# A change to a kernel

A Trainium2 kernel in Tile. Each change is traced through the code before it is run; then its result is given, and at the end why.

## The inputs

From the reference program:

~~~python
D_MODEL = 1024
BATCH = 1
SEQ = 128
DEPTH = 2
DEC_BATCH = 1
DEC_SEQ = 512
PAST_LEN = 128
GRID_W = 64
HEAD_DIM = 64
GROUP_W = D_MODEL // 4
N_HEADS_GRP = GROUP_W // HEAD_DIM
DA_SUB = HEAD_DIM // 2
CONV_K = 3
MLA_Q_RANK = 256
MLA_KV_RANK = 128
MLA_NOPE = 64
MLA_ROPE = 32
MLA_V = 64
MLA_SCALE = (MLA_NOPE + MLA_ROPE) ** -0.5
NA_WIN_H = 8
NA_WIN_W = 16
NA_COL_BLOCK = 16
NA_BAND_W = 2 * NA_WIN_W
ROPE_BASE = 10000.0
Q_BLOCK = 128
EPS = 1e-6
NEG_INF = -1e30
IN_SIZES = (GROUP_W,) * 8 + (MLA_Q_RANK, MLA_KV_RANK, MLA_ROPE, GROUP_W) + (GROUP_W,) * 4
D_IN = sum(IN_SIZES)
kernel_name = 'hybrid_parallel_groups_flow_step'
_drawn_inputs = setup_inputs
def setup_inputs(seed: int = 0) -> dict:
    key = jax.random.key(seed)
    ks = jax.random.split(key, 24)
    H = N_HEADS_GRP
    def nrm(k, shape, s):
        return jax.random.normal(k, shape, jnp.float32) * s
    return {
        'x_prompt': nrm(ks[0], (BATCH, SEQ, D_MODEL), 1.0),
        'x_sample': nrm(ks[1], (DEC_BATCH, DEC_SEQ, D_MODEL), 1.0),
        'cache_a_k': nrm(ks[2], (DEC_BATCH, DEPTH, PAST_LEN, H, HEAD_DIM), 1.0),
        'cache_a_v': nrm(ks[3], (DEC_BATCH, DEPTH, PAST_LEN, H, HEAD_DIM), 1.0),
        'cache_c_kv': nrm(ks[4], (DEC_BATCH, DEPTH, PAST_LEN, MLA_KV_RANK), 1.0),
        'cache_c_kpe': nrm(ks[5], (DEC_BATCH, DEPTH, PAST_LEN, MLA_ROPE), 1.0),
        'cache_d_k': nrm(ks[6], (DEC_BATCH, DEPTH, PAST_LEN, H, HEAD_DIM), 1.0),
        'cache_d_v': nrm(ks[7], (DEC_BATCH, DEPTH, PAST_LEN, H, HEAD_DIM), 1.0),
        'c': nrm(ks[8], (DEC_BATCH, D_MODEL), 1.0),
        'c_ctx': nrm(ks[9], (D_MODEL,), 1.0),
        'ada_w': nrm(ks[10], (DEPTH, D_MODEL, 3 * D_MODEL), 0.5 * D_MODEL ** -0.5),
        'ada_b': nrm(ks[11], (DEPTH, 3 * D_MODEL), 0.01),
        'norm_g': 1.0 + nrm(ks[12], (DEPTH, D_MODEL), 0.05),
        'w_in': nrm(ks[13], (DEPTH, D_MODEL, D_IN), D_MODEL ** -0.5),
        'da_lambda': nrm(ks[14], (DEPTH, 4, DA_SUB), 0.1),
        'da_subln_g': 1.0 + nrm(ks[15], (DEPTH, HEAD_DIM), 0.05),
        'conv_w': nrm(ks[16], (DEPTH, CONV_K, GROUP_W), CONV_K ** -0.5),
        'mla_q_norm_g': 1.0 + nrm(ks[17], (DEPTH, MLA_Q_RANK), 0.05),
        'mla_w_uq': nrm(ks[18], (DEPTH, MLA_Q_RANK, H * (MLA_NOPE + MLA_ROPE)), MLA_Q_RANK ** -0.5),
        'mla_kv_norm_g': 1.0 + nrm(ks[19], (DEPTH, MLA_KV_RANK), 0.05),
        'mla_w_ukv': nrm(ks[20], (DEPTH, MLA_KV_RANK, H * (MLA_NOPE + MLA_V)), MLA_KV_RANK ** -0.5),
        'na_rpb': nrm(ks[21], (DEPTH, H, 2 * NA_WIN_H - 1, 2 * NA_WIN_W - 1), 0.1),
        'w_out': nrm(ks[22], (DEPTH, D_MODEL, D_MODEL), D_MODEL ** -0.5),
        'final_norm_g': 1.0 + nrm(ks[23], (D_MODEL,), 0.05),
    }
def setup_inputs(seed=0):
    import zlib
    import numpy as np
    out = dict(_drawn_inputs(seed))
    spreads = {}
    factors = {'cache_a_k': 3.368,
     'cache_a_v': 3.11,
     'cache_c_kv': 8.0,
     'cache_c_kpe': 8.0,
     'cache_d_k': 6.331,
     'cache_d_v': 5.354,
     'ada_b': 4.071,
     'da_lambda': 4.115,
     'da_subln_g': 8.0,
     'mla_q_norm_g': 8.0,
     'mla_w_uq': 3.275,
     'na_rpb': 64.0}
    for name, (base, spread) in spreads.items():
        noise = np.random.default_rng([zlib.crc32(name.encode()), seed]).standard_normal(out[name].shape)
        drawn = base * np.exp(spread * noise) if base else spread * noise
        out[name] = __import__('jax').numpy.asarray(drawn.astype(out[name].dtype))
    for name, factor in factors.items():
        out[name] = (out[name] * factor).astype(out[name].dtype)
    return out
~~~

## The kernel

This version passes the check below. Parts that the changes do not touch are left out, as marked.

~~~python
# ... lines 1 to 4 stand in the diff
import concourse.tile as tile
import concourse.bacc as bacc
from concourse import mybir
from concourse._compat import with_exitstack
from concourse.bass_utils import run_bass_kernel_spmd
F32 = mybir.dt.float32
F32R = mybir.dt.float32r
AF = mybir.ActivationFunctionType
OP = mybir.AluOpType
AX = mybir.AxisListType
# ... lines 15 to 21 stand in the diff
H = 4
EPS = 1e-6
NEG = -1e30
# ... lines 25 to 29 left out
C_W = 928
BIAS_OFF = (0, 384, 896, 1408)
BIAS_W = 1792
def pieces():
    out, off = {}, 0
    for name, n, kk in TM_CHUNKS:
        out[name] = []
        for i in range(8 // kk):
            out[name].append((off, kk, n))
            off += 128 * kk * n
    for name in FM_TILES:
        out[name] = [(off, 8, 128)]
# ... lines 42 to 115 stand in the diff
    def wpiece(l, name, idx):
        off, kk, n = PIECES[name][idx]
# ... lines 118 to 128 stand in the diff
        return v(hi), v(lo)
    def ada(l, groups):
# ... lines 131 to 145 stand in the diff
            for j in range(4):
                src = pb[:, 32 * j:32 * j + 2]
                if g < 4:
                    fb = 2 * g + j // 2
                    if j % 2 == 0:
                        V.tensor_scalar(modB[:, l, fb], src, sp[:, l, fb:fb + 1], None, op0=OP.add)
# ... lines 152 to 154 left out
                else:
                    fb = 4 * (g - 4) + j
                    V.tensor_scalar(modG[:, l, fb], src, sp[:, l, 16 + fb:17 + fb], None, op0=OP.add)
    def rms_rows(xv):
        acc = t640("acc")
        for kt in range(8):
            if kt == 0:
                S.activation(acc[:, :NT], xv[:, kt], AF.Square)
            else:
                sq = t640("sq")
                S.activation(sq[:, :NT], xv[:, kt], AF.Square)
                V.tensor_add(acc[:, :NT], acc[:, :NT], sq[:, :NT])
# ... lines 167 to 173 stand in the diff
        return rstd
    def h_stage(l, xv):
        rstd = rms_rows(xv)
        for kt in range(8):
            xr = t640("xr")
            V.tensor_mul(xr[:, :NT], xv[:, kt], rstd)
# ... lines 180 to 187 stand in the diff
        a01, a23, a4 = sctile(), sctile(), mmtile()
        accs = [a01[:, 0, :n], a01[:, 1, :n], a23[:, 0, :n], a23[:, 1, :n], a4[:, :n]]
        kt = 0
        for idx, (_, kk, _) in enumerate(PIECES[name]):
            wh, wl = wpiece(l, name, idx)
# ... lines 193 to 200 left out
    def tm_seq(l, name, evac):
        w = [wpiece(l, name, p) for p in range(2)]
        for t in range(5):
            acc = mmtile()
# ... lines 205 to 211 left out
    def fm_mm(wh, wl, evac):
        for hf in range(2):
            acc = mmtile()
# ... lines 215 to 220 left out
    def rope_tile(x, t, n):
        tmp = t640("ropet")
# ... lines 223 to 231 left out
        V.tensor_add(x, x, tmp[:, :32 * n])
    def stack_t(dst, views, m):
        pt = ttile().bitcast(F32R)
        for n, v in enumerate(views):
# ... lines 236 to 248 stand in the diff
    QT = (0, 1, 2, 3, 4)
    KT = (0, 1, 2, 3, 5, 4)
    def softmax(pv, src, scale, negscale):
        mx = small(1)
        V.tensor_reduce(mx, src, AX.XY if len(src.shape) == 3 else AX.X, OP.max)
        nb = small(1)
        V.tensor_scalar(nb, mx, negscale, None, op0=OP.mult)
        sm = small(1)
# ... lines 257 to 263 stand in the diff
    def t_split(blocks):
        pt = ttile()
# ... lines 266 to 277 stand in the diff
        nq = len(plist)
        w = 128 * nq
        po = ttile()
        per = 4 // nq
        done = 0
        for g in range(0, len(kidx), per):
            ks = kidx[g:g + per]
            hi, lo = t_split([p[:, (g + a) * 128:(g + a + 1) * 128] for a in range(len(ks)) for p in plist])
            for a, k in enumerate(ks):
                PE.matmul(po[:, :w], vs[:, k], hi[:, a * w:(a + 1) * w], start=(done == 0), stop=False)
                done += 1
                PE.matmul(po[:, :w], vs[:, k], lo[:, a * w:(a + 1) * w], start=False,
                          stop=(done == len(kidx)))
        av_evac(po, dst, 0, w)
    def gate_y(b, o_sb):
        V.tensor_mul(yt[:, b], yt[:, b], o_sb)
# ... lines 294 to 345 stand in the diff
            S.activation(sq[:, :, :, 32:64], qv, AF.Copy)
            V.tensor_sub(sq[:, :, :, 64:96], qv, sq[:, :, :, 0:32].bitcast(F32))
# ... lines 348 to 355 stand in the diff
            vs = vsplit(ast[:, :, 512 + 64 * h:576 + 64 * h])
            def unit(t, lat):
                pp, sums = [], []
                sm2 = small(2)
                for m in range(2):
                    sc = sctile()
                    q = qs[0:96, m, 128 * t:128 * t + 128]
                    p = t640("p")
                    if lat:
# ... lines 365 to 367 left out
                        src, pv, w = sc[:, :, :320], p[:, :NT].rearrange("p (h c) -> p h c", h=2), NT
                    else:
                        PE.matmul(sc[:, 0, :128], q, ks[0:96, m, 640:768], start=True, stop=True)
                        src, pv, w = sc[:, 0, :128], p[:, :128], 128
# ... lines 372 to 383 left out
            if h % 2:
                sqr = t640("osq")
                S.activation(sqr[:, :NT], osb, AF.Square)
                rst = t640("orst")
                for hf in range(2):
                    c = slice(hf * 320, (hf + 1) * 320)
                    pm = mmtile()
                    PE.matmul(pm[:, :320], bones, sqr[:, c], start=True, stop=True)
                    S.activation(rst[:, c], pm[:, :320], AF.Ln, bias=epst, scale=1.0 / 64)
# ... lines 393 to 411 stand in the diff
            blocks = []
            if t < 5:
# ... lines 414 to 420 stand in the diff
            PE.matmul(pk, hi[:, 0:128], ukl, start=False, stop=False)
            PE.matmul(pk, lo[:, 0:128], ukh, start=False, stop=True)
            evac_copy(cst[:, t, 416:928], pk)
            if t < 5:
                pq = ttile()
                for k in range(2):
                    c = slice(128 + 128 * k, 256 + 128 * k)
                    PE.matmul(pq[:, :384], hi[:, c], uqh[k], start=(k == 0), stop=False)
                    PE.matmul(pq[:, :384], hi[:, c], uql[k], start=False, stop=False)
                    PE.matmul(pq[:, :384], lo[:, c], uqh[k], start=False, stop=(k == 1))
# ... lines 431 to 437 stand in the diff
                evac_copy(yt[:, b, c], acc)
            fm_mm(wh, wl, ev_z)
        ytf = yt.rearrange("p b n -> p (b n)")
        S.activation(ytf, ytf, AF.Silu)
# ... lines 442 to 455 stand in the diff
            q3 = None
# ... lines 457 to 477 stand in the diff
            vs = vsplit(cst[:, :, 480 + 128 * h:544 + 128 * h])
            def unit(t, lat):
                sc = sctile()
                p = t640("p")
                qc = slice(128 * t, 128 * t + 128)
                for dst_, kc in (((sc[:, 0, :320], slice(0, 320)), (sc[:, 1, :320], slice(320, 640)))
# ... lines 484 to 487 left out
                if lat:
                    src, pv, w = sc[:, :, :320], p[:, :NT].rearrange("p (h c) -> p h c", h=2), NT
                else:
                    src, pv, w = sc[:, 0, :128], p[:, :128], 128
                s = softmax(pv, src, scc, -scc)
                r = small(1)
                V.reciprocal(r, s)
                V.tensor_scalar(p[:, :w], p[:, :w], r, None, op0=OP.mult)
                return p
            for qp in range(2):
                pl = [unit(2 * qp + a, True) for a in range(2)]
                av(vs, pl, (0, 1, 2, 3, 5), osb[hb:hb + 64, qp * 256:(qp + 1) * 256])
# ... lines 500 to 529 stand in the diff
                n = kc[1] - kc[0]
                qc = slice(128 * q, 128 * q + 128)
                PE.matmul(sc[:, 0, n0:n0 + n], qs[:, 0, qc], ks[:, 0, kc[0]:kc[1]], start=True, stop=False)
                PE.matmul(sc[:, 0, n0:n0 + n], qs[0:64, 1, qc], ks[0:64, 0, kc[0]:kc[1]],
# ... lines 534 to 536 left out
            for j in range(4):
                sc = sctile()
# ... lines 539 to 542 left out
                mx, nb, sm, r = small(1), small(1), small(1), small(1)
# ... lines 544 to 551 left out
            first = True
            for group in (((5, (0, 1, 2, 3)),), ((1, (0, 1, 2)),), ((2, (1, 2, 3)),),
# ... lines 554 to 556 left out
                hi, lo = t_split(blocks)
# ... lines 558 to 579 left out
        for f in range(2):
# ... lines 581 to 608 left out
            def ev_b(hf, c, acc):
                V.tensor_mul(cv_[:, c], acc, cv_[:, c])
            fm_mm(wh, wl, ev_b)
            gate_y(2 + f, cv_[:, :NT])
        if l == 0:
# ... lines 614 to 641 stand in the diff
    c[0:64, 128:192] = 1.0
    c[64:128, 192:256] = 1.0
    inv = (1.0 / (10000.0 ** (np.arange(0, 16, 2, dtype=np.float32) / np.float32(16)))).astype(np.float32)
    t = np.arange(LAT)
    ar = (t % ROWS).astype(np.float32)[:, None] * inv
    ac = (t // ROWS).astype(np.float32)[:, None] * inv
# ... lines 648 to 652 left out
def bias_layout(rpb):
# ... lines 654 to 658 left out
    for j, (lo, hi) in enumerate(((0, 256), (0, 384), (128, 512), (256, 512))):
        key = np.arange(lo, hi)
# ... lines 661 to 676 left out
    cv = np.stack([f["c"][0], f["c_ctx"]], axis=1)
# ... lines 678 to 683 left out
    sm = np.zeros((L, 128, 64), np.float32)
# ... lines 685 to 695 left out
    sizes = (256,) * 8 + (256, 128, 32, 256) + (256,) * 4
# ... lines 697 to 709 left out
        kt = 0
# ... lines 711 to 715 left out
    uq = f["mla_w_uq"].reshape(L, 2, 128, H, 96)
    uq = np.concatenate([uq[..., :64].reshape(L, 2, 128, 256), uq[..., 64:].reshape(L, 2, 128, 128)], axis=-1)
# ... lines 718 to 725 left out
    ins = {k: nc.dram_tensor(k, v.shape, F32, kind="ExternalInput").ap() for k, v in a.items()}
    shapes = {"yt": (8, 128, NT), "sak": (L, 128, 256), "sav": (L, 128, 256), "sckv": (L, 128, 128),
              "skpe": (L, 128, 32), "sdk": (L, 128, 256), "sdv": (L, 128, 256)}
    outs = {k: nc.dram_tensor(k, s, F32, kind="ExternalOutput").ap() for k, s in shapes.items()}
# ... lines 730 to 740 left out
~~~

## The check

Each version is built for the chip and then run in the instruction-level simulator with its race detector on. The run must end, and the outputs must be finite and agree with the reference within bounds. A version can fail by a data race, a semaphore race, a deadlock, NaN or inf, wrong values, a read of memory that it has not written, or a refusal by the build. The simulator fills memory that was never written with NaN and refuses most reads of bytes that still belong to an earlier tile. Tile gives a tile its slot at its first write; tiles of one tag take their slots in the order in which the code first writes them, while other ready work may be reordered; a deadlock over slots is found when the kernel is built.

## Change 1, to the kernel above

~~~diff
--- before.py
+++ after.py
@@ -1,4 +1,5 @@
 import math
+import re
 from contextlib import ExitStack
 import numpy as np
 import concourse.bass as bass
@@ -15,7 +16,7 @@
 PSUM = bass.MemoryType.PSUM
 DRAM = bass.MemoryType.DRAM
 L = 2
-TCKW = dict(schedule_with_timeline_sim=True)
+TCKW = {}
 D = 1024
 NT = 640
 LAT = 512
@@ -42,74 +43,319 @@
         off += 128 * 8 * 128
     return out, off
 PIECES, W_TOTAL = pieces()
+class View:
+    def __init__(self, root, chain, p, idx):
+        self.root, self.chain, self.p, self.idx = root, chain, p, idx
+    @property
+    def shape(self):
+        return (self.p[1] - self.p[0],) + self.idx.shape
+    def _then(self, step, p, idx):
+        return View(self.root, self.chain + (step,), p, idx)
+    def __getitem__(self, key):
+        k = key if isinstance(key, tuple) else (key,)
+        a = k[0]
+        p0, p1 = self.p
+        if isinstance(a, int):
+            p, idx = (p0 + a, p0 + a + 1), self.idx
+        else:
+            lo, hi, _ = a.indices(p1 - p0)
+            p, idx = (p0 + lo, p0 + hi), self.idx[k[1:]]
+        return self._then(("get", key), p, idx)
+    def rearrange(self, pattern, **sizes):
+        left, right = (re.findall(r"\([^)]*\)|\S+", x) for x in pattern.split("->"))
+        idx = self.idx
+        if left[0] == right[0]:
+            left, right = left[1:], right[1:]
+            dims = []
+            for token, n in zip(left, idx.shape):
+                names = token.strip("()").split()
+                known = [sizes.get(x) for x in names]
+                rest = n
+                for x in known:
+                    rest = rest // x if x else rest
+                dims += [(x, y or rest) for x, y in zip(names, known)]
+            order = [x for token in right for x in token.strip("()").split()]
+            names = [x for x, _ in dims]
+            idx = idx.reshape([y for _, y in dims]).transpose([names.index(x) for x in order])
+            size = dict(dims)
+            idx = idx.reshape([math.prod(size[x] for x in t.strip("()").split()) for t in right])
+        return self._then(("rearrange", pattern, sizes), self.p, idx)
+    def to_broadcast(self, shape):
+        return self._then(("broadcast", shape), self.p, np.broadcast_to(self.idx, tuple(shape)[1:]))
+    def bitcast(self, dtype):
+        return self._then(("bitcast", dtype), self.p, self.idx)
+    @property
+    def dtype(self):
+        return next((s[1] for s in reversed(self.chain) if s[0] == "bitcast"), self.root.dtype)
+    def box(self):
+        lo, hi = int(self.idx.min()), int(self.idx.max()) + 1
+        if self.root.space == "psum":
+            return (0, 128, lo // 512 * 512, -(-hi // 512) * 512)
+        return (*self.p, lo, hi)
+    def real(self):
+        ap = self.root.tile
+        for step in self.chain:
+            if step[0] == "get":
+                ap = ap[step[1]]
+            elif step[0] == "rearrange":
+                ap = ap.rearrange(step[1], **step[2])
+            elif step[0] == "broadcast":
+                ap = ap.to_broadcast(step[1])
+            else:
+                ap = ap.bitcast(step[1])
+        return ap
+class Planned(View):
+    def __init__(self, shape, dtype, tag, bufs, space):
+        self._dtype, self.tag, self.bufs, self.space = dtype, tag, bufs, space
+        self.full = tuple(shape)
+        n = math.prod(shape[1:])
+        super().__init__(self, (), (0, shape[0]), np.arange(n, dtype=np.int32).reshape(shape[1:]))
+        self.tile, self.left, self.ops, self.writes, self.reads = None, 0, [], [], []
+    @property
+    def dtype(self):
+        return self._dtype
+class Op:
+    __slots__ = ("n", "calls", "deps", "order", "prio", "cost", "tiles", "start", "end", "left",
+                 "users", "allocs", "engine")
+class Plan:
+    SAME, CROSS = 60, 200
+    def __init__(self):
+        self.ops, self.tags, self.offset = [], {}, 0
+    def tile(self, shape, dtype, name="t", tag=None, bufs=1, space="sbuf"):
+        t = Planned(shape, dtype, tag or name, bufs, space)
+        self.tags.setdefault(t.tag, []).append(t)
+        return t
+    def engine(self, *names):
+        plan = self
+        class Proxy:
+            def __getattr__(self, method):
+                return lambda *a, **k: plan.add({e: (method, a, k) for e in names})
+        return Proxy()
+    def add(self, calls):
+        op = Op()
+        op.n, op.calls, op.prio = len(self.ops), calls, len(self.ops) + self.offset
+        op.cost = {e: self.price(e, *c) for e, c in calls.items()}
+        method, args, kw = next(iter(calls.values()))
+        outs = [args[0]] + ([kw["accum_out"]] if kw.get("accum_out") is not None else [])
+        ins = [x for x in (*args[1:], *kw.values()) if isinstance(x, View) and x is not kw.get("accum_out")]
+        deps, tiles = set(), []
+        for v in ins:
+            if isinstance(v, View):
+                b = v.box()
+                deps.update(o for o, x in v.root.writes if _meet(b, x))
+        for v in outs:
+            if isinstance(v, View):
+                b = v.box()
+                r = v.root
+                deps.update(o for o, x in r.writes if _meet(b, x))
+                deps.update(o for o, x in r.reads if _meet(b, x))
+        for v in outs:
+            if isinstance(v, View):
+                b = v.box()
+                r = v.root
+                r.writes = [w for w in r.writes if not _inside(w[1], b)] + [(op.n, b)]
+                r.reads = [w for w in r.reads if not _inside(w[1], b)]
+                tiles.append(r)
+        for v in ins:
+            v.root.reads.append((op.n, v.box()))
+            tiles.append(v.root)
+        op.tiles = list(dict.fromkeys(tiles))
+        for t in op.tiles:
+            t.ops.append(op.n)
+        op.deps, op.order, op.allocs = deps, set(), []
+        self.ops.append(op)
+    @staticmethod
+    def price(engine, method, args, kw):
+        size = lambda v: v.idx.size if isinstance(v, View) else 1
+        views = [x for x in (*args, *kw.values()) if isinstance(x, View)]
+        psum = any(v.root.space == "psum" for v in views)
+        n = max(size(v) for v in views)
+        if engine == "PE":
+            if method == "transpose":
+                return 56 if args[1].dtype == F32R else 107
+            m, n = size(args[1]), size(args[2])
+            if args[1].dtype == F32R:
+                return max(n / 2.4, 107 * m / 128)
+            return n * 0.7 if m <= 32 else max(4 * n / 2.4, 214)
+        if engine == "ACT":
+            n = size(args[1])
+            aps = sum(isinstance(kw.get(x), View) for x in ("bias", "scale"))
+            return n / 1.2 + (51 if psum else 93) + 93 * aps + (93 if kw.get("accum_out") is not None else 0)
+        if engine == "DVE":
+            if method == "reciprocal":
+                return 8.3 * n + 70
+            fast = method in ("tensor_copy", "tensor_scalar", "memset") and not psum
+            return n * (0.52 if fast else 1.04) + 70
+        if engine == "SP":
+            return 60
+        return 2.2 * n + 100
+    def link(self):
+        for ts in self.tags.values():
+            ts.sort(key=lambda t: t.ops[0])
+            for k, t in enumerate(ts):
+                first = self.ops[t.ops[0]]
+                first.allocs.append(t)
+                t.left = len(t.ops)
+                if k:
+                    first.order.add(ts[k - 1].ops[0])
+        for op in self.ops:
+            op.deps.discard(op.n)
+            op.order.discard(op.n)
+            op.order -= op.deps
+    def schedule(self):
+        self.link()
+        ops = self.ops
+        engines = sorted({e for o in ops for e in o.calls})
+        ready = {e: [] for e in engines}
+        free = dict.fromkeys(engines, 0.0)
+        slots = {tag: [0.0] * ts[0].bufs for tag, ts in self.tags.items()}
+        waiting = []
+        dma = 0.0
+        for o in ops:
+            o.users, o.left, o.engine = [], len(o.deps) + len(o.order), None
+        for o in ops:
+            for d in o.deps:
+                ops[d].users.append(o)
+            for d in o.order:
+                ops[d].users.append(o)
+        def push(o):
+            if any(not slots[t.tag] for t in o.allocs):
+                waiting.append(o)
+                return
+            r0 = max([min(slots[t.tag]) for t in o.allocs] + [ops[d].start for d in o.order] + [0.0])
+            for e in o.calls:
+                r = r0 + (self.CROSS if o.allocs and r0 else 0.0)
+                for d in o.deps:
+                    x = ops[d]
+                    lag = 0 if e == "PE" and x.engine == "PE" else self.SAME if x.engine == e else self.CROSS
+                    r = max(r, x.end + lag)
+                ready[e].append((r, o))
+        for o in ops:
+            if not o.left:
+                push(o)
+        out = []
+        while len(out) < len(ops):
+            best = None
+            for e in engines:
+                if ready[e]:
+                    t0 = free[e]
+                    r, o = min(ready[e], key=lambda w: (max(w[0], t0), w[1].prio))
+                    if best is None or max(r, t0) < best[0]:
+                        best = (max(r, t0), e, o)
+            if not best:
+                print(len(out),len(ops))
+                for w in waiting: print('wait',w.n,next(iter(w.calls.values()))[0],[(t.tag,len(slots[t.tag])) for t in w.allocs])
+                nd=sorted([o for o in ops if o.left and o.engine is None],key=lambda o:o.n)[:3]
+                for w in nd: print(w.n,next(iter(w.calls.values()))[0],w.left,[ (d,ops[d].engine) for d in w.deps if not ops[d].engine],[(d) for d in w.order if not ops[d].engine])
+                for tag,ts in self.tags.items():
+                    if not slots[tag] and ts[-1].left==len(ts[-1].ops) : print(tag,[(k,t.left,[n for n in t.ops if not ops[n].engine][:4]) for k,t in enumerate(ts) if 0<t.left<len(t.ops)])
+            assert best, "no instruction can be issued"
+            start, e, o = best
+            for x in o.calls:
+                ready[x] = [w for w in ready[x] if w[1] is not o]
+            o.engine, o.start = e, start
+            free[e] = start + o.cost[e]
+            o.end = free[e]
+            if e == "SP":
+                v = next(x for x in o.calls[e][1] if isinstance(x, View))
+                took = (v.p[1] - v.p[0]) * v.idx.size * 4 / 300.0
+                dma = max(dma, start + 600) + max(took, 450)
+                o.end = dma + 1500
+            out.append(o)
+            for t in o.allocs:
+                slots[t.tag].remove(min(slots[t.tag]))
+            for u in o.users:
+                u.left -= 1
+                if not u.left:
+                    push(u)
+            for t in o.tiles:
+                t.left -= 1
+                if not t.left:
+                    slots[t.tag].append(max(ops[n].end for n in t.ops))
+                    again, waiting[:] = waiting[:], []
+                    for w in again:
+                        push(w)
+        self.makespan = max(o.end for o in ops)
+        return out
+    def emit(self, engines, pools):
+        live = {}
+        for op in self.schedule():
+            for t in op.tiles:
+                if t.tile is None:
+                    t.tile = pools[t.space].tile(list(t.full), t.dtype, name="t", tag=t.tag, bufs=t.bufs)
+            method, args, kw = op.calls[op.engine]
+            fix = lambda x: x.real() if isinstance(x, View) else x
+            getattr(engines[op.engine], method)(*[fix(x) for x in args], **{k: fix(x) for k, x in kw.items()})
+def _meet(a, b):
+    return a[0] < b[1] and b[0] < a[1] and a[2] < b[3] and b[2] < a[3]
+def _inside(a, b):
+    return b[0] <= a[0] and a[1] <= b[1] and b[2] <= a[2] and a[3] <= b[3]
 @with_exitstack
 def body(ctx: ExitStack, tc: tile.TileContext, i, o):
     nc = tc.nc
-    V, S, G, PE = nc.vector, nc.scalar, nc.gpsimd, nc.tensor
-    cp = ctx.enter_context(tc.tile_pool(name="cp", bufs=1))
-    wk = ctx.enter_context(tc.tile_pool(name="wk", bufs=2))
-    ps = ctx.enter_context(tc.tile_pool(name="ps", bufs=2, space=PSUM))
-    dr = ctx.enter_context(tc.tile_pool(name="dr", bufs=1, space=DRAM))
+    pools = {"sbuf": ctx.enter_context(tc.tile_pool(name="sb", bufs=1)),
+             "psum": ctx.enter_context(tc.tile_pool(name="ps", bufs=1, space=PSUM)),
+             "dram": ctx.enter_context(tc.tile_pool(name="dr", bufs=1, space=DRAM))}
+    R = Plan()
+    V, S, PE, SP, EV = R.engine("DVE"), R.engine("ACT"), R.engine("PE"), R.engine("SP"), None
     def mmtile():
-        return ps.tile([128, 512], F32, name="mm", tag="mm")
+        return R.tile([128, 512], F32, tag="mm", bufs=2, space="psum")
     def ttile():
-        return ps.tile([128, 512], F32, name="pt", tag="pt")
+        return R.tile([128, 512], F32, tag="pt", bufs=2, space="psum")
     def sctile():
-        return ps.tile([128, 2, 512], F32, name="sc", tag="sc")
+        return R.tile([128, 2, 512], F32, tag="sc", bufs=2, space="psum")
     def t640(name):
-        return wk.tile([128, 660], F32, name=name, tag="t640", bufs=6)
-    small_n = [0]
+        return R.tile([128, 660], F32, tag="t640", bufs=6)
     def small(n):
-        small_n[0] += 1
-        return wk.tile([128, n], F32, name="sm", tag=f"sm{n}", bufs=6)
-    ident = cp.tile([128, 128], F32, name="ident")
-    nc.sync.dma_start(ident, i["consts"][:, 0:128])
-    ones = cp.tile([128, 128], F32, name="ones")
+        return R.tile([128, n], F32, tag=f"sm{n}", bufs=6)
+    ident = R.tile([128, 128], F32, name="ident")
+    SP.dma_start(ident, i["consts"][:, 0:128])
+    ones = R.tile([128, 128], F32, name="ones")
     V.memset(ones, 1.0)
-    bones = cp.tile([128, 128], F32, name="bones")
-    nc.sync.dma_start(bones, i["consts"][:, 128:256])
-    rope = cp.tile([128, 4, 64], F32, name="rope")
-    nc.sync.dma_start(rope, i["consts"][:, 256:512].rearrange("p (t c) -> p t c", t=4))
-    identr = cp.tile([128, 128], F32R, name="identr")
+    bones = R.tile([128, 128], F32, name="bones")
+    SP.dma_start(bones, i["consts"][:, 128:256])
+    rope = R.tile([128, 4, 64], F32, name="rope")
+    SP.dma_start(rope, i["consts"][:, 256:512].rearrange("p (t c) -> p t c", t=4))
+    identr = R.tile([128, 128], F32R, name="identr")
     V.tensor_copy(identr, ident)
-    sp = cp.tile([128, L, 64], F32, name="sp")
-    nc.sync.dma_start(sp, i["small"].rearrange("l p c -> p l c"))
-    fg = cp.tile([128, 8], F32, name="fg")
-    nc.sync.dma_start(fg, i["finalg"])
-    kvg = cp.tile([128, L, 128], F32, name="kvg")
-    nc.sync.dma_start(kvg, i["kvg"].rearrange("l c -> (l c)").partition_broadcast(128)
+    sp = R.tile([128, L, 64], F32, name="sp")
+    SP.dma_start(sp, i["small"].rearrange("l p c -> p l c"))
+    fg = R.tile([128, 8], F32, name="fg")
+    SP.dma_start(fg, i["finalg"])
+    kvg = R.tile([128, L, 128], F32, name="kvg")
+    SP.dma_start(kvg, i["kvg"].rearrange("l c -> (l c)").partition_broadcast(128)
                       .rearrange("p (l c) -> p l c", l=L))
-    epst = cp.tile([128, 1], F32, name="epst")
+    epst = R.tile([128, 1], F32, name="epst")
     V.memset(epst, EPS)
-    lamt = cp.tile([128, L, 4, 32], F32, name="lamt")
-    nc.sync.dma_start(lamt, i["lam"].rearrange("l a c -> (l a c)").partition_broadcast(128)
+    lamt = R.tile([128, L, 4, 32], F32, name="lamt")
+    SP.dma_start(lamt, i["lam"].rearrange("l a c -> (l a c)").partition_broadcast(128)
                       .rearrange("p (l a c) -> p l a c", l=L, a=4))
-    cs = cp.tile([128, 8, 32], F32, name="cs")
+    cs = R.tile([128, 8, 32], F32, name="cs")
     V.memset(cs, 0.0)
-    cv = cp.tile([128, 8, 2], F32, name="cv")
-    nc.sync.dma_start(cv, i["cvec"])
+    cv = R.tile([128, 8, 2], F32, name="cv")
+    SP.dma_start(cv, i["cvec"])
     S.activation(cs[:, :, 0:2], cv, AF.Silu)
-    neglam = cp.tile([128, L], F32, name="neglam")
-    lprod = cp.tile([128, L, 2, 32], F32, name="lprod")
-    lsum = cp.tile([128, L, 2], F32, name="lsum")
+    neglam = R.tile([128, L], F32, name="neglam")
+    lprod = R.tile([128, L, 2, 32], F32, name="lprod")
+    lsum = R.tile([128, L, 2], F32, name="lsum")
     for l in range(L):
         V.tensor_mul(lprod[:, l], lamt[:, l, 0:4:2, :], lamt[:, l, 1:4:2, :])
     V.tensor_reduce(lsum, lprod, AX.X, OP.add)
     S.activation(lsum, lsum, AF.Exp)
     V.tensor_sub(neglam, lsum[:, :, 1], lsum[:, :, 0])
-    ga = cp.tile([128, L], F32, name="ga")
+    ga = R.tile([128, L], F32, name="ga")
     for l in range(L):
         li = 0.8 - 0.6 * math.exp(-0.3 * l)
         V.tensor_scalar(neglam[:, l:l + 1], neglam[:, l:l + 1], -li, None, op0=OP.add)
         V.tensor_scalar(ga[:, l:l + 1], sp[:, l, 32:33], 1.0 - li, None, op0=OP.mult)
-    modA = cp.tile([128, L, 8, 2], F32, name="modA")
-    modB = cp.tile([128, L, 8, 2], F32, name="modB")
-    modG = cp.tile([128, L, 8, 2], F32, name="modG")
-    b1 = cp.tile([128, L, 8], F32, name="b1")
+    modA = R.tile([128, L, 8, 2], F32, name="modA")
+    modB = R.tile([128, L, 8, 2], F32, name="modB")
+    modG = R.tile([128, L, 8, 2], F32, name="modG")
+    b1 = R.tile([128, L, 8], F32, name="b1")
     V.tensor_scalar(b1, sp[:, :, 8:16], 1.0, None, op0=OP.add)
     hh = [None] * 8
     hl = [None] * 8
-    xdram = dr.tile([8, 128, NT], F32, name="xdram")
+    xdram = R.tile([8, 128, NT], F32, name="xdram", space="dram")
     def split(hi, lo, src, bits):
         S.activation(hi, src, AF.Copy)
         V.tensor_sub(lo, src, bits(hi))
@@ -118,11 +364,11 @@
         src = i["win"][l, off:off + 128 * kk * n].rearrange("(p c) -> p c", p=128)
         return wsplit(src, kk, n)
     def wsplit(src, kk, n):
-        raw = wk.tile([128, 1024], F32, name="wraw", tag="wraw", bufs=2)
-        hi = wk.tile([128, 1024], F32R, name="whi", tag="whi", bufs=2)
-        lo = wk.tile([128, 1024], F32R, name="wlo", tag="wlo", bufs=2)
+        raw = R.tile([128, 1024], F32, name="wraw", tag="wraw", bufs=2)
+        hi = R.tile([128, 1024], F32R, name="whi", tag="whi", bufs=2)
+        lo = R.tile([128, 1024], F32R, name="wlo", tag="wlo", bufs=2)
         m = kk * n
-        nc.sync.dma_start(raw[:, :m], src)
+        SP.dma_start(raw[:, :m], src)
         S.activation(hi[:, :m], raw[:, :m], AF.Copy)
         V.tensor_sub(lo[:, :m], raw[:, :m], hi[:, :m].bitcast(F32))
         v = lambda t: t[:, :m].rearrange("p (k n) -> p k n", k=kk)
@@ -131,15 +377,15 @@
         for g in groups:
             pa = ttile()
             for pc in range(4):
-                raw = wk.tile([128, 1024], F32, name="wraw", tag="wraw", bufs=2)
-                nc.sync.dma_start(raw, i["adaw"][l, g, pc].rearrange("p a b -> p (a b)"))
+                raw = R.tile([128, 1024], F32, name="wraw", tag="wraw", bufs=2)
+                SP.dma_start(raw, i["adaw"][l, g, pc].rearrange("p a b -> p (a b)"))
                 for kk in range(2):
                     kt = 2 * pc + kk
                     for j in range(4):
                         PE.matmul(pa[32 * j:32 * j + 32, 0:128], cs[:, kt, :],
                                   raw[:, kk * 512 + j * 128:kk * 512 + (j + 1) * 128],
                                   start=(kt == 0), stop=(kt == 7))
-            sb = wk.tile([128, 128], F32, name="adasb", bufs=1)
+            sb = R.tile([128, 128], F32, name="adasb", bufs=1)
             S.activation(sb, pa[:, 0:128], AF.Copy)
             pb = ttile()
             PE.transpose(pb[:, 0:128], sb, ident)
@@ -167,7 +413,7 @@
         pst = sctile()
         for hf in range(2):
             PE.matmul(pst[:, hf, :320], ones, acc[:, hf * 320:(hf + 1) * 320], start=True, stop=True)
-        rstd = wk.tile([128, NT], F32, name="rstd", bufs=1)
+        rstd = R.tile([128, NT], F32, name="rstd", bufs=1)
         rv = rstd.rearrange("p (h c) -> p h c", h=2)
         S.activation(rv, pst[:, :, :320], AF.Ln, bias=epst, scale=1.0 / D)
         S.activation(rstd, rstd, AF.Exp, scale=-0.5)
@@ -180,8 +426,8 @@
             for s, c0, c1 in ((0, 0, LAT), (1, LAT, NT)):
                 S.activation(xr[:, c0:c1], xr[:, c0:c1], AF.Identity,
                              bias=modB[:, l, kt, s:s + 1], scale=modA[:, l, kt, s:s + 1])
-            hh[kt] = cp.tile([128, NT], F32R, name="hh", tag=f"hh{kt}")
-            hl[kt] = cp.tile([128, NT], F32R, name="hl", tag=f"hl{kt}")
+            hh[kt] = R.tile([128, NT], F32R, name="hh", tag=f"hh{kt}")
+            hl[kt] = R.tile([128, NT], F32R, name="hl", tag=f"hl{kt}")
             split(hh[kt], hl[kt], xr[:, :NT], lambda t: t.bitcast(F32))
     def tm_chunk(l, name):
         n = PIECES[name][0][2]
@@ -236,13 +482,9 @@
             PE.transpose(pt[:m, n * 128:(n + 1) * 128], v, identr)
         w = 128 * len(views)
         return pt[:m, :w].bitcast(F32)
-    ev = [0]
-    def evac_copy(dst, src):
-        ev[0] += 1
-        if ev[0] % 2:
-            S.activation(dst, src, AF.Copy)
-        else:
-            V.tensor_copy(dst, src)
+    def evac_copy(dst, src, scale=1.0):
+        R.add({"ACT": ("activation", (dst, src, AF.Copy), {"scale": scale}),
+               "DVE": ("tensor_scalar", (dst, src, scale, None), {"op0": OP.mult})})
     def build_stack(dst, view, m, tiles):
         evac_copy(dst[:m, 0:512], stack_t(dst, [view(t) for t in tiles[:4]], m))
         evac_copy(dst[:m, 512:128 * len(tiles)], stack_t(dst, [view(t) for t in tiles[4:]], m))
@@ -257,7 +499,7 @@
         S.activation(pv, src, AF.Exp, bias=nb, scale=scale, accum_out=sm)
         return sm
     def vsplit(src):
-        vs = wk.tile([128, 6, 128], F32R, name="vs", tag="vs", bufs=2)
+        vs = R.tile([128, 6, 128], F32R, name="vs", tag="vs", bufs=2)
         S.activation(vs[:, :, 0:64], src, AF.Copy)
         V.tensor_sub(vs[:, :, 64:128], src, vs[:, :, 0:64].bitcast(F32))
         return vs
@@ -266,12 +508,12 @@
         for n, b in enumerate(blocks):
             PE.transpose(pt[:, n * 128:(n + 1) * 128], b, ident)
         w = 128 * len(blocks)
-        hi = wk.tile([128, 512], F32R, name="thi", tag="thi", bufs=3)
-        lo = wk.tile([128, 512], F32R, name="tlo", tag="tlo", bufs=3)
+        hi = R.tile([128, 512], F32R, name="thi", tag="thi", bufs=3)
+        lo = R.tile([128, 512], F32R, name="tlo", tag="tlo", bufs=3)
         split(hi[:, :w], lo[:, :w], pt[:, :w], lambda t: t.bitcast(F32))
         return hi, lo
     def av_evac(po, dst, hb, n):
-        tmp = wk.tile([64, 512], F32, name="avt", tag="avt", bufs=1)
+        tmp = R.tile([64, 512], F32, name="avt", tag="avt", bufs=1)
         S.activation(tmp[:, :n], po[64:128, :n], AF.Copy)
         V.tensor_add(dst, po[0:64, :n], tmp[:, :n])
     def av(vs, plist, kidx, dst):
@@ -294,52 +536,52 @@
     x_cur = None
     for l in range(L):
         if l == 0:
-            cst = cp.tile([128, 6 * C_W], F32, name="cst", tag="cst")
+            cst = R.tile([128, 6 * C_W], F32, name="cst", tag="cst")
             x_cur = cst[:, :8 * NT].rearrange("p (k n) -> p k n", k=8)
             for kt in range(8):
-                nc.sync.dma_start(x_cur[:, kt], i["xt"][kt])
+                SP.dma_start(x_cur[:, kt], i["xt"][kt])
             ada(0, range(4))
         h_stage(l, x_cur)
         xsrc = i["xt"] if l == 0 else xdram
-        ast = cp.tile([128, 6, 768], F32, name="ast", tag="adst")
-        nc.sync.dma_start(ast[:, 5, 256:512], i["cak"][l])
-        nc.sync.dma_start(ast[:, 5, 512:768], i["cav"][l])
+        ast = R.tile([128, 6, 768], F32, name="ast", tag="adst")
+        SP.dma_start(ast[:, 5, 256:512], i["cak"][l])
+        SP.dma_start(ast[:, 5, 512:768], i["cav"][l])
         accs = tm_chunk(l, "a")
         for t in range(5):
             evac_copy(ast[:, t, 0:512], accs[t])
         for t in range(4):
             rope_tile(ast[:, t, 0:512], t, 16)
-        nc.sync.dma_start(o["sak"][l], ast[:, 4, 256:512])
+        SP.dma_start(o["sak"][l], ast[:, 4, 256:512])
         accs = tm_chunk(l, "av")
         for t in range(5):
             evac_copy(ast[:, t, 512:768], accs[t])
-        nc.sync.dma_start(o["sav"][l], ast[:, 4, 512:768])
-        cstt = cp.tile([128, 6 * C_W], F32, name="cst", tag="cst")
+        SP.dma_start(o["sav"][l], ast[:, 4, 512:768])
+        cstt = R.tile([128, 6 * C_W], F32, name="cst", tag="cst")
         cst = cstt.rearrange("p (t c) -> p t c", t=6)
         R0 = 416
-        nc.sync.dma_start(cst[:, 5, R0 + 256:R0 + 384], i["cckv"][l])
-        nc.sync.dma_start(cst[:, 5, 384:416], i["ckpe"][l])
+        SP.dma_start(cst[:, 5, R0 + 256:R0 + 384], i["cckv"][l])
+        SP.dma_start(cst[:, 5, 384:416], i["ckpe"][l])
         accs = tm_chunk(l, "c")
-        ss = wk.tile([128, 2, 5], F32, name="css", bufs=1)
+        ss = R.tile([128, 2, 5], F32, name="css", bufs=1)
         junk = t640("junk")
         for t in range(5):
             S.activation(junk[:, 0:256], accs[t][:, 0:256], AF.Square, accum_out=ss[:, 0, t:t + 1])
             S.activation(junk[:, 256:384], accs[t][:, 256:384], AF.Square, accum_out=ss[:, 1, t:t + 1])
             V.tensor_copy(cst[:, t, R0:R0 + 384], accs[t][:, 0:384])
             V.tensor_copy(cst[:, t, 384:416], accs[t][:, 384:416])
-        rs = wk.tile([128, 2, 5], F32, name="crs", bufs=1)
+        rs = R.tile([128, 2, 5], F32, name="crs", bufs=1)
         S.activation(rs[:, 0], ss[:, 0], AF.Ln, bias=epst, scale=1.0 / 256)
         S.activation(rs[:, 1], ss[:, 1], AF.Ln, bias=epst, scale=1.0 / 128)
         S.activation(rs, rs, AF.Exp, scale=-0.5)
-        nc.sync.dma_start(o["skpe"][l], cst[:, 4, 384:416])
+        SP.dma_start(o["skpe"][l], cst[:, 4, 384:416])
         sca = 32 ** -0.5
         oa = []
         for h in range(H):
             hb = 64 * (h % 2)
             if h % 2 == 0:
-                osb = wk.tile([128, NT], F32, name="osb", tag="osb", bufs=2)
-            sq = wk.tile([128, 5, 2, 96], F32R, name="sq", tag="sqt", bufs=1)
-            sk = wk.tile([128, 6, 2, 96], F32R, name="sk", tag="skt", bufs=1)
+                osb = R.tile([128, NT], F32, name="osb", tag="osb", bufs=2)
+            sq = R.tile([128, 5, 2, 96], F32R, name="sq", tag="sqt", bufs=1)
+            sk = R.tile([128, 6, 2, 96], F32R, name="sk", tag="skt", bufs=1)
             qv = ast[:, 0:5, 64 * h:64 * h + 64].rearrange("p t (m c) -> p t m c", m=2)
             kv = ast[:, 0:6, 256 + 64 * h:320 + 64 * h].rearrange("p t (m c) -> p t m c", m=2)
             S.activation(sq[:, :, :, 0:32], qv, AF.Copy)
@@ -348,8 +590,8 @@
             S.activation(sk[:, :, :, 0:32], kv, AF.Copy)
             S.activation(sk[:, :, :, 64:96], kv, AF.Copy)
             V.tensor_sub(sk[:, :, :, 32:64], kv, sk[:, :, :, 0:32].bitcast(F32))
-            qs = wk.tile([128, 2, NT], F32R, name="qs", tag="qs", bufs=2)
-            ks = wk.tile([128, 2, 768], F32R, name="ks", tag="ks", bufs=2)
+            qs = R.tile([128, 2, NT], F32R, name="qs", tag="qs", bufs=2)
+            ks = R.tile([128, 2, 768], F32R, name="ks", tag="ks", bufs=2)
             for m in range(2):
                 build_stack(qs[:, m], lambda t: sq[:, t, m], 96, QT)
                 build_stack(ks[:, m], lambda t: sk[:, t, m], 96, KT)
@@ -393,19 +635,19 @@
                 S.activation(rst[:, :NT], rst[:, :NT], AF.Exp, scale=-0.5)
                 V.scalar_tensor_tensor(osb, osb, ga[:, l:l + 1], rst[:, :NT], op0=OP.mult, op1=OP.mult)
                 oa.append(osb)
-        craw = wk.tile([128, 1024], F32, name="wraw", tag="wraw", bufs=2)
-        nc.sync.dma_start(craw[:, 0:768], i["wuq"][l])
-        uq = wk.tile([128, 2, 2, 384], F32R, name="uq", tag="bias", bufs=1)
+        craw = R.tile([128, 1024], F32, name="wraw", tag="wraw", bufs=2)
+        SP.dma_start(craw[:, 0:768], i["wuq"][l])
+        uq = R.tile([128, 2, 2, 384], F32R, name="uq", tag="bias", bufs=1)
         uqh = [uq[:, 0, k] for k in range(2)]
         uql = [uq[:, 1, k] for k in range(2)]
         for k in range(2):
             v = craw[:, k * 384:(k + 1) * 384]
             V.tensor_scalar(v, v, sp[:, l, 40 + k:41 + k], None, op0=OP.mult)
             split(uqh[k], uql[k], v, lambda t: t.bitcast(F32))
-        craw = wk.tile([128, 1024], F32, name="wraw", tag="wraw", bufs=2)
-        nc.sync.dma_start(craw[:, 0:512], i["wukv"][l])
-        ukh = wk.tile([128, 512], F32R, name="ukh", tag="q3", bufs=2)
-        ukl = wk.tile([128, 512], F32R, name="ukl", tag="q3", bufs=2)
+        craw = R.tile([128, 1024], F32, name="wraw", tag="wraw", bufs=2)
+        SP.dma_start(craw[:, 0:512], i["wukv"][l])
+        ukh = R.tile([128, 512], F32R, name="ukh", tag="q3", bufs=2)
+        ukl = R.tile([128, 512], F32R, name="ukl", tag="q3", bufs=2)
         split(ukh, ukl, craw[:, 0:512], lambda t: t.bitcast(F32))
         for t in range(6):
             ckv = cst[:, t, R0 + 256:R0 + 384]
@@ -414,7 +656,7 @@
                 V.scalar_tensor_tensor(ckv, ckv, rs[:, 1, t:t + 1], kvg[:, l], op0=OP.mult, op1=OP.mult)
                 blocks = [cst[:, t, R0:R0 + 128], cst[:, t, R0 + 128:R0 + 256]]
             if t == 4:
-                nc.sync.dma_start(o["sckv"][l], ckv)
+                SP.dma_start(o["sckv"][l], ckv)
             hi, lo = t_split([ckv] + blocks)
             pk = ttile()
             PE.matmul(pk, hi[:, 0:128], ukh, start=True, stop=False)
@@ -431,7 +673,7 @@
                 V.tensor_scalar(cst[:, t, 0:384], pq[:, :384], rs[:, 0, t:t + 1], None, op0=OP.mult)
         for t in range(4):
             rope_tile(cst[:, t, 256:416], t, 5)
-        yt = cp.tile([128, 8, NT], F32, name="yt", tag="yt")
+        yt = R.tile([128, 8, NT], F32, name="yt", tag="yt")
         for b, name in enumerate(FM_TILES[:8]):
             wh, wl = wpiece(l, name, 0)
             def ev_z(hf, c, acc, b=b):
@@ -442,14 +684,14 @@
         gate_y(0, oa[0])
         gate_y(1, oa[1])
         def head_qk(qv, kv, qpv):
-            sq = wk.tile([128, 5, 288], F32R, name="sq", tag="sqt", bufs=1)
-            sk = wk.tile([128, 6, 128], F32R, name="sk", tag="skt", bufs=1)
+            sq = R.tile([128, 5, 288], F32R, name="sq", tag="sqt", bufs=1)
+            sk = R.tile([128, 6, 128], F32R, name="sk", tag="skt", bufs=1)
             dup = lambda v, n: v[:, :, None, :].to_broadcast([128, 5, 2, n])
             S.activation(sq[:, :, 0:128].rearrange("p t (d c) -> p t d c", d=2), dup(qv, 64), AF.Copy)
             V.tensor_sub(sq[:, :, 128:192], qv, sq[:, :, 0:64].bitcast(F32))
             split(sk[:, :, 0:64], sk[:, :, 64:128], kv, lambda t: t.bitcast(F32))
-            qs = wk.tile([128, 2, NT], F32R, name="qs", tag="qs", bufs=2)
-            ks = wk.tile([128, 2, 768], F32R, name="ks", tag="ks", bufs=2)
+            qs = R.tile([128, 2, NT], F32R, name="qs", tag="qs", bufs=2)
+            ks = R.tile([128, 2, 768], F32R, name="ks", tag="ks", bufs=2)
             build_stack(qs[:, 0], lambda t: sq[:, t, 0:128], 128, QT)
             build_stack(qs[:, 1], lambda t: sq[:, t, 128:192], 64, QT)
             build_stack(ks[:, 0], lambda t: sk[:, t], 128, KT)
@@ -457,21 +699,21 @@
             if qpv is not None:
                 S.activation(sq[:, :, 192:256].rearrange("p t (d c) -> p t d c", d=2), dup(qpv, 32), AF.Copy)
                 V.tensor_sub(sq[:, :, 256:288], qpv, sq[:, :, 192:224].bitcast(F32))
-                q3 = wk.tile([128, NT], F32R, name="q3", tag="q3", bufs=2)
+                q3 = R.tile([128, NT], F32R, name="q3", tag="q3", bufs=2)
                 build_stack(q3, lambda t: sq[:, t, 192:288], 96, QT)
             return qs, ks, q3
         pe = cst[:, :, 384:416]
-        sk = wk.tile([128, 6, 96], F32R, name="skp", tag="skt", bufs=1)
+        sk = R.tile([128, 6, 96], F32R, name="skp", tag="skt", bufs=1)
         S.activation(sk[:, :, 0:32], pe, AF.Copy)
         S.activation(sk[:, :, 64:96], pe, AF.Copy)
         V.tensor_sub(sk[:, :, 32:64], pe, sk[:, :, 0:32].bitcast(F32))
-        k3 = wk.tile([128, 768], F32R, name="k3", tag="k3", bufs=1)
+        k3 = R.tile([128, 768], F32R, name="k3", tag="k3", bufs=1)
         build_stack(k3, lambda t: sk[:, t], 96, KT)
         scc = 96 ** -0.5
         for h in range(H):
             hb = 64 * (h % 2)
             if h % 2 == 0:
-                osb = wk.tile([128, NT], F32, name="osb", tag="osb", bufs=2)
+                osb = R.tile([128, NT], F32, name="osb", tag="osb", bufs=2)
             qs, ks, q3 = head_qk(cst[:, 0:5, 64 * h:64 * h + 64],
                                  cst[:, :, 416 + 128 * h:480 + 128 * h],
                                  cst[:, 0:5, 256 + 32 * h:288 + 32 * h])
@@ -500,30 +742,26 @@
             av(vs, [unit(4, False)], (4,), osb[hb:hb + 64, LAT:NT])
             if h % 2:
                 gate_y(4 + h // 2, osb)
-        dst = cp.tile([128, 6, 768], F32, name="dst", tag="adst")
-        nc.sync.dma_start(dst[:, 5, 256:512], i["cdk"][l])
-        nc.sync.dma_start(dst[:, 5, 512:768], i["cdv"][l])
+        dst = R.tile([128, 6, 768], F32, name="dst", tag="adst")
+        SP.dma_start(dst[:, 5, 256:512], i["cdk"][l])
+        SP.dma_start(dst[:, 5, 512:768], i["cdv"][l])
         def ev_d(c0, scale):
             def f(t, acc):
-                ev[0] += 1
-                if ev[0] % 2:
-                    S.activation(dst[:, t, c0:c0 + 256], acc, AF.Copy, scale=scale)
-                else:
-                    V.tensor_scalar(dst[:, t, c0:c0 + 256], acc, scale, None, op0=OP.mult)
+                evac_copy(dst[:, t, c0:c0 + 256], acc, scale)
             return f
         tm_seq(l, "dq", ev_d(0, 0.125))
         tm_seq(l, "dk", ev_d(256, 1.0))
-        nc.sync.dma_start(o["sdk"][l], dst[:, 4, 256:512])
+        SP.dma_start(o["sdk"][l], dst[:, 4, 256:512])
         tm_seq(l, "dv", ev_d(512, 1.0))
-        nc.sync.dma_start(o["sdv"][l], dst[:, 4, 512:768])
+        SP.dma_start(o["sdv"][l], dst[:, 4, 512:768])
         JK = (((0, 256), (512, 640)), ((0, 384), (512, 640)), ((128, 640),), ((256, 640),))
         JT = ((0, 1, 5), (0, 1, 2, 5), (1, 2, 3, 5), (2, 3, 5))
         for h in range(H):
             hb = 64 * (h % 2)
             if h % 2 == 0:
-                osb = wk.tile([128, NT], F32, name="osb", tag="osb", bufs=2)
-            bt = wk.tile([128, BIAS_W], F32, name="bt", tag="bias", bufs=1)
-            nc.sync.dma_start(bt, i["bias"][l, h])
+                osb = R.tile([128, NT], F32, name="osb", tag="osb", bufs=2)
+            bt = R.tile([128, BIAS_W], F32, name="bt", tag="bias", bufs=1)
+            SP.dma_start(bt, i["bias"][l, h])
             qs, ks, _ = head_qk(dst[:, 0:5, 64 * h:64 * h + 64], dst[:, :, 256 + 64 * h:320 + 64 * h], None)
             vs = vsplit(dst[:, :, 512 + 64 * h:576 + 64 * h])
             def scores(sc, q, kc, n0):
@@ -614,28 +852,30 @@
             ada(0, (4, 5))
             ada(1, range(6))
         for b in range(8):
-            hh[b] = cp.tile([128, NT], F32R, name="yh", tag=f"hh{b}")
-            hl[b] = cp.tile([128, NT], F32R, name="yl", tag=f"hl{b}")
+            hh[b] = R.tile([128, NT], F32R, name="yh", tag=f"hh{b}")
+            hl[b] = R.tile([128, NT], F32R, name="yl", tag=f"hl{b}")
             split(hh[b], hl[b], yt[:, b], lambda t: t.bitcast(F32))
-        cstt = cp.tile([128, 6 * C_W], F32, name="cst", tag="cst")
+        cstt = R.tile([128, 6 * C_W], F32, name="cst", tag="cst")
         xn = cstt[:, :8 * NT].rearrange("p (k n) -> p k n", k=8)
         for fb in range(8):
             wh, wl = wsplit(i["wout"][l, fb].rearrange("p a b -> p (a b)"), 8, 128)
             xo = t640("xo")
-            nc.sync.dma_start(xo[:, :NT], xsrc[fb])
+            SP.dma_start(xo[:, :NT], xsrc[fb])
             def ev_o(hf, c, acc, fb=fb):
                 for s, c0, c1 in (((0, 0, 320),) if hf == 0 else ((0, 320, LAT), (1, LAT, NT))):
                     V.scalar_tensor_tensor(xn[:, fb, c0:c1], acc[:, c0 - hf * 320:c1 - hf * 320],
                                            modG[:, l, fb, s:s + 1], xo[:, c0:c1], op0=OP.mult, op1=OP.add)
             fm_mm(wh, wl, ev_o)
             if l == 0:
-                nc.sync.dma_start(xdram[fb], xn[:, fb])
+                SP.dma_start(xdram[fb], xn[:, fb])
         x_cur = xn
     rstd = rms_rows(x_cur)
     for kt in range(8):
         yo = t640("yo")
         V.scalar_tensor_tensor(yo[:, :NT], x_cur[:, kt], fg[:, kt:kt + 1], rstd, op0=OP.mult, op1=OP.mult)
-        nc.sync.dma_start(o["yt"][kt], yo[:, :NT])
+        SP.dma_start(o["yt"][kt], yo[:, :NT])
+    with tc.manual_schedule():
+        R.emit({"DVE": nc.vector, "ACT": nc.scalar, "PE": nc.tensor, "SP": nc.sync}, pools)
 def const_table():
     c = np.zeros((128, 512), np.float32)
     c[:, 0:128] = np.eye(128, dtype=np.float32)
~~~

### Trace

1. Hunks in order.
 - `import re`: used only by the new pattern parser.
 - `TCKW = {}`: the timeline-simulated scheduling option goes.
 - New classes `View`, `Planned`, `Op`, `Plan`: a recorder and list scheduler with its own dependency boxes, slot counts and emission.
 - Head of `body`: one SBUF, one PSUM and one DRAM pool; `mm`, `pt`, `sc` keep 2 slots each, `t640` and `sm*` keep 6; `V, S, PE, SP` become recorders.
 - Constants, `wsplit`, `ada`, `rms_rows`, `h_stage`, `vsplit`, `t_split`, `av_evac`: the same tiles through `R.tile`, the same DMAs through `SP`.
 - `evac_copy` and `ev_d`: the planner picks ACT or DVE instead of alternation.
 - Layer loop: the same mechanical substitution for `cst`, `adst`, `osb`, `qs`, `ks`, `q3`, `bias`, `hh*`, `hl*`.
 - End: `with tc.manual_schedule(): R.emit(...)`.

2. Does `View` reproduce shapes? `sc[:, 1, :320]`: `a` is a slice, so `p=(0,128)` and `idx = self.idx[(1, slice(0,320))]`, values 512..831. `ast[:, 0:5, 64:128]` with "p t (m c) -> p t m c", m=2: the leading `p` is dropped, dims become t=5, m=2, c=32. `dup` indexes with `None` and broadcasts to (5,2,64). `xdram[fb]` keeps idx (128,640) with p=(fb,fb+1), and `real()` replays `tile[fb]`. These close by the replay in `real()`.

3. Is each operand recorded in the right direction? `outs = [args[0]]` plus `accum_out`; the remaining `View`s are `ins`. DMA to `o[...]` has a non-`View` output, filtered by `isinstance(v, View)`. Matmul with `start=False` writes the same box, so it follows its predecessor by `deps.update(o for o, x in r.writes if _meet(b, x))`. Closed.

4. `evac_copy` records ACT `(dst, src, AF.Copy)` with `scale`, and DVE `tensor_scalar` with `op0=OP.mult`. Both compute src*scale, and the Trainium skill's PSUM page lets both engines read PSUM. The old `ev_d` did the same on both branches. Closed.

5. Can the planner's own assertion fire? `link` sorts each tag by first op and chains the first ops with `order`. Take the oldest unissued op X. Every earlier op has been issued, and no later tile of X's tag holds a counted slot, so the holders are at most those live at that point in the code. Printed tags: `cst` (1 slot): x, then `cstt`, then `xn`, each finished before the next. `adst`: `ast` then `dst`. `osb` (2): `oa[0]`, `oa[1]`, both read by `gate_y` before C begins. `pt` (2): `po` plus one `t_split` tile. Nothing printed blocks X, so `assert best` does not fire on these lines.

6. Are all writes to a tile held until the tile has a slot? The slot test is `if any(not slots[t.tag] for t in o.allocs)`, and only `first = self.ops[t.ops[0]]` receives `allocs`. A later op of the tile is gated only if its box meets that of an earlier one. For `sq` in A the second copy, columns 32:64, has box 32..928, and the first has 0..896. They meet, so it waits. Closed for `sq`.

7. `qs`: the first evacuation covers 0:512, the second 512:640; the boxes are disjoint, so the second is ungated. However, the `pt` chain places head h's stack transposes after the `po` of head h-1, which follows all score matmuls of head h-2. A `qs` slot is therefore counted free before either evacuation. Closed in practice by the `pt` order.

8. `sc`, shape [128,2,512], 2 slots. `box()` for PSUM returns `lo // 512 * 512` to the rounded-up end: bank 0 is 0..512, bank 1 is 512..1024. `_meet` requires `a[2] < b[3] and b[2] < a[3]`; 0 < 1024 is true, 512 < 512 is false. So a matmul into `sc[:, 1, :320]` has no dependency on the one into `sc[:, 0, :320]`, and carries no `allocs`. Question: can it be issued while the tile has no slot?

9. Group C by hand, head h, lat units u0..u3, with `for dst_, kc in (((sc[:, 0, :320], slice(0, 320)), (sc[:, 1, :320], slice(320, 640)))`. Operands are `qs`, `ks`, `q3`, `k3`, complete for all units once the stacks are built; the matmul lines themselves are left out, but the destinations are printed.
 - u0 and u1 issue bank 0 and take both `sc` slots.
 - u2's first bank-0 op enters `waiting`, since `slots["sc"]` is empty.
 - u2's first bank-1 op has no slot test and only past dependencies, so its `r` is at or before `free["PE"]`.
 - u1's `tensor_reduce` has `r = x.end + 200`, later than PE's next free time, so the u2 bank-1 op starts earlier and is picked. u3's follows likewise.
The planner has therefore issued writes to u2 and u3 before u1's reduce and Exp, the ops that release its slot.

10. What does emission do? `emit` walks that order, and `if t.tile is None` creates u2's real tile at the bank-1 matmul. Tile gives the slot at the first write, which is now this matmul. The tag really has two slots, so it must wait for release of an older tile, by readers that stand later in the emitted order.

11. Could such a wait resolve, since the readers are on other engines? For C alone, u0's and u1's readers need only earlier PE work, so on a running machine they might release. Group A is tighter: `for m in range(2)` gives eight lat tiles per head, s0..s7, with `src = sc[:, :, :320]`. The matmul lines are left out, but the two halves lie in different banks, and the Trainium skill's PSUM page says one matmul targets one bank, so each half has its own matmul. `q` and `ks` come from finished stacks, so the bank-1 matmuls of s2..s7 are all free to run after s1.

12. PE order in A then contains, assuming bank 0 is written first as in C: s0, s1, bank 1 of s2, s3, s4 and so on, before bank 0 of s2. Tile s4 needs a slot that s2 or s3 holds. s2 releases only after its softmax, which reads both banks, and so after s2's bank-0 matmul. That matmul stands later on PE than the s4 write. `tc.manual_schedule()` keeps PE in the emitted order, so s4 waits for something behind itself. That is a cycle even if later readers on other engines are tolerated.

13. Does the planner see this? s2's bank-0 op is held by `slots`, while `t.left` is decremented by the early bank-1 ops without any slot being consumed. So it counts two slots while more than two tiles are in use, and completes without its assertion. `tm_chunk` has the same shape with `a01[:, 1, :n]` in the second chunk.

14. Remaining places. The `hh*` rewrites wait for old readers through one-slot tags and first-op gating, and each is first written by one full-width `split`. `xn` writes wait on `yh`, which needs `gate_y(4..5)` and so the last C reads of `cst`. `xdram` reads depend on its writes by partition box. No further fault is found.

15. Weighing: operands and values look faithful, so wrong values are unlikely. The fault met first is the slot cycle on `sc`: second-bank matmuls escape the slot gate and are emitted under an order that can no longer be altered. A slot deadlock is found at build, so the forecast is a deadlock.

Verdict before the run: it deadlocks (chance of passing: 7 in 100).

### Result

The version deadlocked.

~~~text
DeadlockException: Deadlock detected!
Tile t_113 (needed by I-114, InstDMACopy from kernel.py::288) is waiting for a slot of tag 'cst' of pool 'sb' (bufs=1); all of that tag's slots are held by t_89.
Tile t_197 (needed by I-198, InstTensorTensor from kernel.py::288) is waiting for a slot of tag 't640' of pool 'sb' (bufs=6); all of that tag's slots are held by t_103, t_189, t_195, t_85, t_93, t_98.
If the tiles on a line above must be live at the same time, raise bufs= for their tag or give some of them another tag.
  line 970, in kernel: with tile.TileContext(nc, **TCKW) as tc:
~~~

## Trying a fix

Step 8 names the mechanism, an ungated second write, but places it on `sc`; the message shows `cst` and `t640`. `link` gives slot test and tag order only to `first`. The `ckpe` DMA into columns 384:416 misses the `cckv` box, so `SP` issues it early. It fits I-114: t_113 waits for t_89, the x tile. x needs the eight `xr` multiplies; I-198, `InstTensorTensor`, fits the third. Of the six `t640` holders, t_189 and t_195 fit two `xr` waiting on `ada`, whose DMAs stand behind I-114. The early t_85, t_93, t_98, t_103 are likely padding memsets of the left-out convolution. `cav`, `cdv` and `sc` share the slip. Ordering every later operation after its tile's first in `link` covers all, unlike reordering single DMAs.

~~~diff
--- before.py
+++ after.py
@@ -199,4 +199,6 @@
                 if k:
                     first.order.add(ts[k - 1].ops[0])
+                for n in t.ops[1:]:
+                    self.ops[n].order.add(t.ops[0])
         for op in self.ops:
             op.deps.discard(op.n)
~~~

No operation can now create a tile before its gated first operation, and a slot is reused only after all operations of the old tile have been emitted. Every slot wait then points backwards. The new edges run from lower to higher operation numbers, so they add no cycle, and slot counts and space stay as they were. A race or another fault that the early deadlock hid remains possible, but a pass is likely. Chance of passing: 83 in 100.

The patched version passed the check.

The run confirms that the added order ends the build's deadlock and that the version passes; it was not run on a chip. It does not show which lines opened t_85, t_93, t_98 and t_103: the padding memsets are a guess at left-out lines. The patch cures the fault. It gives up only the freedom of a disjoint later write to go ahead of its tile's first operation.

## Why change 1 failed

A slot model that reorders instructions must treat whichever operation is emitted first as the one that claims the slot, because Tile gives a tile its slot at its first write. The rule comes from Tile's slot rule and from `if t.tile is None` in `emit`. Before the change these lines were handed to Tile in code order, and Tile keeps the first writes of one tag's tiles in that order.

On a chip. The build stops while the instructions are being ordered, so no program exists and nothing reaches a chip.

The trace in hindsight. The forecast of a deadlock was right, and so was its mechanism, but the tile blamed was wrong. Step 8 decided it: a disjoint later write "carries no `allocs`".
Step 5 holds for code order: "`cst` (1 slot): x, then `cstt`, then `xn`, each finished before the next". In the emitted order a DMA asks for the slot of `cstt` while x still holds it. Its conclusion, that `assert best` does not fire, held.
Step 14 is false: "No further fault is found"; the same gap stands in `cst` and `adst`.
Step 15 is false: "The fault met first is the slot cycle on `sc`"; the message names other tags.
Steps 9 to 13 lean partly on left-out matmul lines, and no run showed their `sc` cycle. The patched version closes that gap too, since the new edge covers `sc`. The result shows, as step 13 said, that the planner's own assertion can pass while the build deadlocks.

To carry over. In a change that reorders instructions by its own slot model, check that every write to a tile, not only the first in code order, waits until that tile holds its slot. Begin with tiles opened by several disjoint DMAs.
